# A change to a kernel

A Trainium2 kernel in Tile. Each change is traced through the code before it is run; then its result is given, and at the end why.

## The inputs

From the reference program:

~~~python
D_MODEL = 1024
BATCH = 1
SEQ = 1024
DEPTH = 1
D_MIX = D_MODEL
MLA_HEADS = 4
MLA_NOPE = 128
MLA_ROPE = 64
MLA_V = 128
MLA_WIDTH = MLA_HEADS * MLA_V
Q_LORA = 256
KV_LORA = 128
ROPE_THETA = 10000.0
Q_BLOCK = 128
RW_HEAD = 64
RW_WIDTH = D_MIX - MLA_WIDTH
RW_HEADS = RW_WIDTH // RW_HEAD
W_LORA = 64
A_LORA = 64
RW_GN_EPS = 64e-5
NORM_EPS = 1e-6
MLA_COLS = Q_LORA + KV_LORA + MLA_ROPE
RW_SHIFT_COLS = 3 * RW_WIDTH + W_LORA + A_LORA
GATE_COLS = D_MIX
D_IN = MLA_COLS + RW_SHIFT_COLS + GATE_COLS
kernel_name = 'hymba_mla_rwkv7_sandwich'
_first_inputs = setup_inputs
_narrow_inputs = setup_inputs
~~~

The reference program's inputs, by name, type and shape:

~~~text
x: float32 [1, 1024, 1024]
positions: int32 [1, 1024]
norm_pre_g: float32 [1, 1024]
w_in: float32 [1, 1024, 3136]
mla_q_norm_g: float32 [1, 256]
mla_w_uq: float32 [1, 256, 768]
mla_kv_norm_g: float32 [1, 128]
mla_w_ukv: float32 [1, 128, 1024]
rw_mu: float32 [1, 1664]
rw_w0: float32 [1, 512]
rw_w2: float32 [1, 64, 512]
rw_a0: float32 [1, 512]
rw_a2: float32 [1, 64, 512]
rw_k_k: float32 [1, 512]
rw_k_a: float32 [1, 512]
rw_r_k: float32 [1, 8, 64]
rw_ln_g: float32 [1, 512]
rw_ln_b: float32 [1, 512]
w_out: float32 [1, 1024, 1024]
norm_post_g: float32 [1, 1024]
~~~

## The kernel

This version passes the check below.

~~~python
import contextlib
import math
import concourse.bass as bass
import concourse.tile as tile
from concourse import mybir
F32 = mybir.dt.float32
F32R = mybir.dt.float32r
BF16 = mybir.dt.bfloat16
I32 = mybir.dt.int32
AF = mybir.ActivationFunctionType
ALU = mybir.AluOpType
AX = mybir.AxisListType
PSUM = bass.MemoryType.PSUM
DRAM = bass.MemoryType.DRAM
T = 1024
D = 1024
HALF = 512
CH = 64
NCH = HALF // CH
CO_R, CO_K, CO_V, CO_X, CO_Z = 448, 960, 1472, 1984, 2112
EPS = 1e-6
GN_EPS = 64e-5
LAM = math.exp(-0.5)
SCALE = 192 ** -0.5
V_MU_R, V_MU_K, V_MU_V, V_MU_X = 0, 4, 8, 12
V_W0, V_A0, V_KK, V_KA, V_RK, V_LG, V_LB = 13, 17, 21, 25, 29, 33, 37
V_PRE, V_QG, V_KVG = 41, 49, 51
NV = 52
C_ID, C_MA, C_CA, C_BO, C_CE, C_IF = 0, 128, 256, 384, 512, 640
NC_ = 672
TWO_PI_PARTS = (6.28125, 0.001934051513671875, 1.2552365660667419e-06, 1.5893254712295857e-08)
def hymba_layer(tc, *args):
    with tc.block(name="layer", schedule_with_timeline_sim=True):
        layer(tc, *args)
def layer(tc, x, pos, w_in, w_out, w_uq, w_ukv, vecs, w2, a2, consts, post_g, out):
    nc = tc.nc
    V, S, G, PE, SP = nc.vector, nc.scalar, nc.gpsimd, nc.tensor, nc.sync
    uid = [0]
    def alloc(pool, shape, tag, dt=F32, bufs=None):
        uid[0] += 1
        kw = {} if bufs is None else {"bufs": bufs}
        return pool.tile(list(shape), dt, tag=tag, name=f"{tag}_{uid[0]}", **kw)
    def rstd(ss, scale):
        G.tensor_scalar(ss, ss, scale, EPS, ALU.mult, ALU.add)
        return G.tensor_tensor(ss, ss, mhalf[:, 0:ss.shape[-1]], ALU.pow)
    def bc(ap, shape):
        return ap.to_broadcast(list(shape))
    with tc.tile_pool(name="sb", bufs=1) as cp, \
            tc.tile_pool(name="psum", bufs=2, space=PSUM) as PP, \
            tc.tile_pool(name="dr", bufs=1, space=DRAM) as dp:
        def pj(shape=(128, 512)):
            return alloc(PP, shape, "pj", bufs=4)
        def wk(shape=(128, 512)):
            return alloc(PP, shape, "wk", bufs=2)
        def chp(shape=(128, 512)):
            return alloc(PP, shape, "ch", bufs=2)
        cst = alloc(cp, (128, NC_), "cst")
        vec = alloc(cp, (128, NV), "vec")
        def load_x(t):
            xh = [alloc(cp, (128, 512), tag) for tag in (("v", "sq"), ("sg", "cs"), ("a", "k"), ("kf", "r"))[t % 4]]
            for i in range(2):
                SP.dma_start(xh[i], x[t * 128:(t + 1) * 128, i * 512:(i + 1) * 512])
            return xh
        xs = {t: load_x(t) for t in range(2)}
        SP.dma_start(cst, consts)
        SP.dma_start(vec, vecs)
        ident = cst[:, C_ID:C_ID + 128]
        maskA = cst[:, C_MA:C_MA + 128]
        causal = cst[:, C_CA:C_CA + 128]
        bones = cst[:, C_BO:C_BO + 128]
        center = cst[:, C_CE:C_CE + 128]
        invf = cst[:, C_IF:C_IF + 32]
        epst = alloc(cp, (128, 2), "epst")
        V.memset(epst[:, 0:1], EPS)
        V.memset(epst[:, 1:2], GN_EPS)
        scmask = alloc(cp, (128, NCH * 65), "scmask", BF16)
        G.memset(scmask, 1.0)
        G.memset(scmask[:, 0::65], 0.0)
        mhalf = alloc(cp, (128, 2), "mhalf")
        V.memset(mhalf, -0.5)
        omm = alloc(cp, (128, 13), "omm")
        V.tensor_scalar(omm, vec[:, 0:13], -1.0, 1.0, ALU.mult, ALU.add)
        oka = alloc(cp, (128, 4), "oka")
        V.tensor_scalar(oka, vec[:, V_KA:V_KA + 4], -0.5, 1.0, ALU.mult, ALU.add)
        hka = alloc(cp, (128, 4), "hka")
        V.tensor_scalar_mul(hka, vec[:, V_KA:V_KA + 4], 0.5)
        nkk = alloc(cp, (128, 4), "nkk")
        V.tensor_scalar_mul(nkk, vec[:, V_KK:V_KK + 4], -0.5)
        hwa = alloc(cp, (128, 8), "hwa")
        V.tensor_scalar_mul(hwa, vec[:, V_W0:V_W0 + 8], 0.5)
        hln = vec[:, V_LG:V_LG + 8]
        plast = alloc(cp, (128, 13), "plast")
        V.memset(plast, 0.0)
        id2 = alloc(cp, (128, 64), "id2")
        for r in (slice(0, 64), slice(64, 128)):
            G.tensor_copy(id2[r], ident[r, r])
        Sst = alloc(cp, (128, 4, 64), "Sst")
        V.memset(Sst, 0.0)
        zs = alloc(dp, (D, T), "zs")
        yrw = alloc(dp, (HALF, T), "yrw")
        cTd = alloc(dp, (2, 128, 2, 3, HALF), "cTd")
        bvd = alloc(dp, (2, 4, 128, HALF), "bvd")
        krd = alloc(dp, (2, 128, 4, 64), "krd")
        E = locals()
        ops = recurrence(tc, E)
        ops.update(attention(tc, E))
        done = {}
        for op in " ".join(PROGRAM).split():
            name = op.rstrip("0123456789")
            with contextlib.ExitStack() as stack:
                for first in BEHIND.get(op, "").split():
                    for ins in done[first]:
                        stack.enter_context(tc.issue_after(ins.ins))
                done[op] = ops[name](*(int(i) for i in op[len(name):]))
PROGRAM = (
    "A0 X0 Z00 P00 E00 B Z01 P01 E01 Z02 P02 E02 P03 E03 I0 M0 Z03 Z04 Z05 Y06 A1 F0 C0 N00 G00 N01 G01 T0 X1",
    "P10 Z10 E10 Z11 P11 E11 Z12 P12 E12 P13 E13 I1 F1 C1 N10 G10 N11 G11 M1 Z13 T1 W Z14 Z15 Z16 Z17 U K J Q0",
    "Q1 Q2 Q3 S",
)
BEHIND = {"X0": "A0", "F0": "A1", "Z11": "C0", "K": "F1", "S": "U", "B": "E00"}
def recurrence(tc, E):
    nc = tc.nc
    V, S, G, PE, SP = nc.vector, nc.scalar, nc.gpsimd, nc.tensor, nc.sync
    alloc, bc = E["alloc"], E["bc"]
    vec, omm, oka, hka, nkk, hwa, hln, plast, Sst = (
        E[k] for k in ("vec", "omm", "oka", "hka", "nkk", "hwa", "hln", "plast", "Sst"))
    ident, maskA, bones, center, scmask, id2 = (E[k] for k in ("ident", "maskA", "bones", "center", "scmask", "id2"))
    epst, x, w_in, w2, a2 = (E[k] for k in ("epst", "x", "w_in", "w2", "a2"))
    zs, yrw, cTd, krd, bvd = (E[k] for k in ("zs", "yrw", "cTd", "krd", "bvd"))
    P1, pj, wk, chp = E["cp"], E["pj"], E["wk"], E["chp"]
    def col(c):
        return vec[:, c:c + 1]
    ev = (slice(0, 64), slice(64, 128))
    le = [(l, e) for l in range(2) for e in range(2)]
    uH = alloc(P1, (128, 8, HALF), "uH", F32R)
    uL = alloc(P1, (128, 8, HALF), "uL", F32R)
    def stage_a(h):
        first = None
        for pr in range(2):
            xs = []
            for q in range(2):
                t = h * 4 + pr * 2 + q
                xh = E["xs"].pop(t, None) or E["load_x"](t)
                ss = alloc(P1, (128, 2), "ss1", bufs=4)
                for i in range(2):
                    junk = alloc(P1, (128, 512), "q", BF16)
                    S.activation(junk, xh[i], AF.Square, accum_out=ss[:, i:i + 1])
                G.tensor_tensor(ss[:, 0:1], ss[:, 0:1], ss[:, 1:2], ALU.add)
                norm = E["rstd"](ss[:, 0:1], 1.0 / D)
                for i in range(2):
                    if h:
                        S.activation(xh[i], xh[i], AF.Copy, scale=ss[:, 0:1])
                    else:
                        V.tensor_scalar(xh[i], xh[i], ss[:, 0:1], 1.0, ALU.mult, ALU.mult)
                xs.append(xh)
            for k2 in range(4):
                ps = pj((128, 2, 256))
                for kk in range(2):
                    kb = k2 * 2 + kk
                    for q in range(2):
                        turned = PE.transpose(ps[:, kk, q * 128:(q + 1) * 128], xs[q][kb // 4][:, (kb % 4) * 128:(kb % 4 + 1) * 128], ident)
                for kk in range(2):
                    kb = k2 * 2 + kk
                    sl = slice(pr * 256, pr * 256 + 256)
                    S.activation(uH[:, kb, sl], ps[:, kk], AF.Copy, scale=col(V_PRE + kb))
                    V.scalar_tensor_tensor(uL[:, kb, sl], ps[:, kk], col(V_PRE + kb),
                                           uH[:, kb, sl].bitcast(F32), ALU.mult, ALU.subtract)
            first = first or turned
        return norm, first
    keys = [None]
    def load_w(src, shape):
        wf = alloc(P1, shape, "wf", bufs=3)
        SP.dma_start(wf, src)
        w_ = alloc(P1, (shape[0], 2) + shape[1:], "w", F32R, bufs=2)
        wh, wl = w_[:, 0], w_[:, 1]
        S.copy(wh, wf)
        n = shape[1]
        for i in range(0, n, max(1, n // 4)):
            sl = slice(i, i + max(1, n // 4))
            if shape[2] > 256:
                for j in range(0, shape[2], 224):
                    js = slice(j, j + 224)
                    G.tensor_tensor(wl[:, sl, js], wf[:, sl, js], wh[:, sl, js].bitcast(F32), ALU.subtract)
            else:
                G.tensor_tensor(wl[:, sl], wf[:, sl], wh[:, sl].bitcast(F32), ALU.subtract)
        return wh, wl
    def proj(c0):
        wh, wl = load_w(w_in[:, c0:c0 + 128].rearrange("(k p) n -> p k n", p=128), (128, 8, 128))
        ps = pj()
        n = 0
        for kb in range(8):
            for w_, u_ in ((wh, uH), (wh, uL), (wl, uH)):
                keys[0] = PE.matmul(ps, w_[:, kb], u_[:, kb], start=(n == 0), stop=(n == 23))
                n += 1
        return ps
    def shifted(ps, vi, tag, bufs):
        o = alloc(P1, (128, 512), tag, bufs=bufs)
        S.activation(o, ps, AF.Copy, scale=omm[:, vi:vi + 1])
        V.scalar_tensor_tensor(o[:, 1:512], ps[:, 0:511], col(vi), o[:, 1:512], ALU.mult, ALU.add)
        S.activation(o[:, 0:1], plast[:, vi:vi + 1], AF.Identity, bias=o[:, 0:1], scale=col(vi))
        S.copy(plast[:, vi:vi + 1], ps[:, 511:512])
        return o
    def lora_load():
        lorat = alloc(P1, (128, 4, 512), "lora", F32R)
        lora.update(w=(lorat[:, 0], lorat[:, 1]), a=(lorat[:, 2], lorat[:, 3]))
        for nm, src in (("w", w2), ("a", a2)):
            wf = alloc(P1, (128, 512), "wf", bufs=3)
            SP.dma_start(wf[0:64], src)
            SP.dma_start(wf[64:128], src)
            wh, wl = lora[nm]
            G.tensor_scalar(wh, wf, 1.0, 1.0, ALU.mult, ALU.mult)
            G.tensor_tensor(wl, wf, wh.bitcast(F32), ALU.subtract)
    def lora_in(h):
        px = shifted(proj(CO_X), V_MU_X, "v", 1)
        th = alloc(P1, (128, 512), "sq")
        S.activation(th[0:64], px[0:64], AF.Tanh)
        xw = alloc(P1, (128, 512), "xw", F32R)
        xa = alloc(P1, (128, 512), "xa", F32R)
        V.tensor_copy(xw[0:64], th[0:64])
        V.tensor_tensor(xw[64:128], th[0:64], xw[0:64].bitcast(F32), ALU.subtract)
        V.tensor_copy(xa[64:128], px[64:128])
        V.tensor_tensor(xa[0:64], px[64:128], xa[64:128].bitcast(F32), ALU.subtract)
        xx[h] = xw, xa
    def lora_mm(nm, xx, cb):
        wh, wl = lora[nm]
        ps = pj()
        PE.matmul(ps, wh[:, cb * 128:(cb + 1) * 128], xx, start=True, stop=False)
        PE.matmul(ps, wl[:, cb * 128:(cb + 1) * 128], xx, start=False, stop=True)
        return ps
    def half_tiles(h):
        AB = alloc(P1, (128, 2, 2, NCH, 128), "AB")
        gs = [dict(
            LS=alloc(P1, (128, 2, NCH, 2, 128), "LS", bufs=2),
            BK=alloc(P1, (128, 2, NCH, 2, 64), "BK", bufs=2),
            AB=AB[:, :, g],
            SV=alloc(P1, (128, NCH, 2, 2, 64), "SV", bufs=2),
        ) for g in range(2)]
        return dict(
            g=gs, AB=AB,
            Dg=alloc(P1, (128, 4, NCH), "Dg", bufs=2),
            sa=alloc(E["dp"], (2, 2, 2, 2, NCH, 32, 32), f"sa{h}"),
        )
    def prep(h, xx, cb, gt):
        LS, Dg = gt["g"][cb // 2]["LS"][:, cb % 2], gt["Dg"][:, cb]
        xw, xa = xx
        pk = proj(CO_K + cb * 128) if (h, cb) == (0, 0) else None
        if pk is not None:
            stack = tc.issue_after(keys[0].ins)
        else:
            stack = contextlib.nullcontext()
        with stack:
            pw = lora_mm("w", xw, cb)
        sg = alloc(P1, (128, NCH, 65), "sg")
        G.memset(sg[:, :, 0:1], 0.0)
        S.activation(sg[:, :, 1:65], pw.rearrange("p (c t) -> p c t", t=64), AF.Tanh, bias=hwa[:, cb:cb + 1], scale=0.5)
        G.tensor_scalar(sg[:, :, 1:65], sg[:, :, 1:65], 0.5, 0.5, ALU.mult, ALU.add)
        pa = lora_mm("a", xa, cb)
        a = alloc(P1, (128, 512), "a")
        S.activation(a, pa, AF.Tanh, bias=hwa[:, 4 + cb:5 + cb], scale=0.5)
        cs = alloc(P1, (128, NCH, 65), "cs")
        V.tensor_tensor_scan(cs.rearrange("p c t -> p (c t)"), scmask, sg.rearrange("p c t -> p (c t)"),
                             0.0, ALU.mult, ALU.add)
        Ed = sg
        S.activation(Ed, cs, AF.Exp, scale=-LAM)
        Ei = cs[:, :, 1:65]
        S.activation(Ei, Ei, AF.Exp, scale=LAM)
        V.tensor_copy(Dg, Ed[:, :, 64])
        k = shifted(proj(CO_K + cb * 128) if pk is None else pk, V_MU_K + cb, "k", 1)
        sq = alloc(P1, (128, 512), "sq")
        S.activation(sq, k, AF.Square, scale=col(V_KK + cb))
        kf = alloc(P1, (128, 512), "kf")
        G.tensor_scalar(kf, a, hka[:, cb:cb + 1], oka[:, cb:cb + 1], ALU.mult, ALU.add)
        V.tensor_tensor(kf, k, kf, ALU.mult)
        aE = a
        V.scalar_tensor_tensor(aE.rearrange("p (c t) -> p c t", t=64), a.rearrange("p (c t) -> p c t", t=64), 1.0, Ei,
                               ALU.add, ALU.mult)
        pl = alloc(P1, (128, NCH, 3, 64), "pl")
        k3 = k.rearrange("p (c t) -> p c t", t=64)
        V.scalar_tensor_tensor(pl[:, :, 1], k3, nkk[:, cb:cb + 1], aE.rearrange("p (c t) -> p c t", t=64),
                               ALU.mult, ALU.mult)
        kf3 = kf.rearrange("p (c t) -> p c t", t=64)
        V.tensor_tensor(pl[0:64, :, 2], kf3[0:64], Ei[0:64], ALU.mult)
        V.tensor_tensor(pl[64:128, :, 0], kf3[64:128], Ei[64:128], ALU.mult)
        for e in range(2):
            r = slice(e * 64, e * 64 + 64)
            V.scalar_tensor_tensor(LS[r, :, e, 0:64], k3[r], vec[r, V_KK + cb:V_KK + cb + 1], Ed[r, :, 0:64],
                                   ALU.mult, ALU.mult)
        rr = shifted(proj(CO_R + cb * 128), V_MU_R + cb, "r", 1)
        r3 = rr.rearrange("p (c t) -> p c t", t=64)
        for e in range(2):
            r = slice(e * 64, e * 64 + 64)
            V.tensor_tensor(LS[r, :, e, 64:128], r3[r], Ed[r, :, 1:65], ALU.mult)
        rk = alloc(P1, (128, 512), "q")
        V.scalar_tensor_tensor(rk, rr, col(V_RK + cb), kf, ALU.mult, ALU.mult)
        pss = (wk if (h, cb) == (1, 0) else chp)((128, 4, 2))
        for w_ in range(4):
            PE.matmul(pss[:, w_], sq[:, w_ * 128:(w_ + 1) * 128], bones[:, 0::64], start=True, stop=True)
        rt = alloc(P1, (128, 4, 2), "rt", bufs=2)
        V.tensor_scalar_max(rt, pss, 1e-24)
        V.reciprocal(rt, rt)
        rn = alloc(P1, (128, NCH), "rn", bufs=2)
        for e in range(2):
            for i in range(2):
                S.copy(rn[e * 64:e * 64 + 64, i::2], rt[i * 64:i * 64 + 64, :, e])
        rs = alloc(P1, (128, NCH, 2), "rs", bufs=2)
        G.memset(rs, 1.0)
        G.tensor_copy(rs[0:64, :, 0], rn[0:64])
        G.tensor_copy(rs[64:128, :, 1], rn[64:128])
        mks = []
        for c4 in range(0, NCH, 4):
            mk = alloc(P1, (128, 4, 128), "st", bufs=2)
            for ci in range(4):
                S.activation(mk[:, ci], maskA, AF.Copy, scale=rn[:, c4 + ci:c4 + ci + 1])
            mks.append(mk)
        v = shifted(proj(CO_V + cb * 128), V_MU_V + cb, "v", 1)
        return dict(rs=rs, mks=mks, rk=rk, v=v, pl=pl)
    def units(h, cb, gt, made):
        l = cb % 2
        LS, BK, AB = (gt["g"][cb // 2][k][:, l] for k in ("LS", "BK", "AB"))
        SV, Dg = gt["g"][cb // 2]["SV"][:, :, :, l], gt["Dg"][:, cb]
        rs, mks, rk, v, pl = (made[k] for k in ("rs", "mks", "rk", "v", "pl"))
        pairs = []
        for c4 in range(0, NCH, 4):
            mk = mks[c4 // 4]
            pE = [wk((128, 4, 128)) for _ in range(2)]
            with tc.manual_schedule(engines={PE.engine}):
                for ci in range(4):
                    for e in range(2):
                        pair = PE.matmul(pE[e][:, ci], pl[ev[e], c4 + ci, 1 - e:3 - e].rearrange("p a b -> p (a b)"),
                                  LS[ev[e], c4 + ci, e, :], start=True, stop=True)
            pairs.append(pair)
            for e in range(2):
                r, o = slice(e * 64, e * 64 + 64), slice(64 - e * 64, 128 - e * 64)
                V.tensor_tensor(AB[r, c4:c4 + 4], pE[e][r], mk[r], ALU.mult)
                V.tensor_tensor(LS[o, c4:c4 + 4, e, :], pE[e][o],
                                bc(maskA[o].unsqueeze(1), (64, 4, 128)), ALU.mult)
        dD = alloc(P1, (128, NCH, 64), "r")
        G.tensor_tensor(dD, bc(id2.unsqueeze(1), (128, NCH, 64)), bc(Dg.unsqueeze(2), (128, NCH, 64)), ALU.mult)
        pB = [wk((128, NCH, 64)) for _ in range(2)]
        with tc.manual_schedule(engines={PE.engine}):
            for c in range(NCH):
                for e in range(2):
                    turned = PE.matmul(pB[e][:, c], pl[ev[e], c, 1 - e:3 - e].rearrange("p a b -> p (a b)"), dD[ev[e], c],
                                       start=True, stop=True)
        for e in range(2):
            V.tensor_tensor(BK[:, :, e], pB[e], bc(rs[:, :, e:e + 1], (128, NCH, 64)), ALU.mult)
        for e in range(2):
            for b in range(2):
                p0 = e * 64 + b * 32
                SP.dma_start(gt["sa"][e, b, l, cb // 2].rearrange("c j t -> j c t"),
                             AB[p0:p0 + 32, :, b * 32:b * 32 + 32])
        pb = pj()
        with tc.issue_after(pairs[0].ins) if (h, cb) == (0, 0) else contextlib.nullcontext():
            PE.matmul(pb, bones, rk, start=True, stop=True)
        bv = alloc(P1, (128, 512), "st", bufs=2)
        end = V.tensor_tensor(bv, pb, v, ALU.mult)
        SP.dma_start(bvd[h, cb], bv)
        pv = chp((128, 4, 128))
        for w_ in range(4):
            PE.matmul(pv[:, w_], v[:, w_ * 128:(w_ + 1) * 128], center, start=True, stop=True)
        S.copy(SV[64:128, 0::2, 0, :], pv[0:64, :, 0:64])
        V.tensor_copy(SV[64:128, 1::2, 0, :], pv[64:128, :, 0:64])
        S.copy(SV[0:64, 0::2, 1, :], pv[0:64, :, 64:128])
        V.tensor_copy(SV[0:64, 1::2, 1, :], pv[64:128, :, 64:128])
        return (end,)
    def inverse(h, gt):
        sa = gt["sa"]
        sx = alloc(E["dp"], (2, 2, 2, 2, NCH, 32, 32), f"sx{h}")
        st = alloc(E["dp"], (2, 2, 2, 2, NCH, 32, 32), f"st{h}")
        rows = "e b l g c i j -> (e b l g c) i j"
        XA = alloc(P1, (128, 2, 1024), "XA")
        X = XA[:, 0].rearrange("p (i c) -> p i c", c=32)
        At = XA[:, 1].rearrange("p (i c) -> p i c", c=32)
        SP.dma_start(At, sa.rearrange(rows))
        G.memset(XA[:, 0], 0.0)
        G.memset(XA[:, 0, 0::33], 1.0)
        for j in range(31):
            n, w = 31 - j, j + 1
            tmp = alloc(P1, (128, 256), "tmp")
            t3 = tmp[:, 0:n * w].rearrange("p (n w) -> p n w", w=w)
            V.tensor_tensor(t3, bc(At[:, j, j + 1:32].unsqueeze(2), (128, n, w)),
                            bc(X[:, j, 0:w].unsqueeze(1), (128, n, w)), ALU.mult)
            V.tensor_tensor(X[:, j + 1:32, 0:w], X[:, j + 1:32, 0:w], t3, ALU.add)
        V.tensor_copy(At, X.rearrange("p i c -> p c i"))
        SP.dma_start(sx.rearrange(rows), X)
        SP.dma_start(st.rearrange(rows), At)
        FX = alloc(P1, (128, 2048), "XA")
        X1 = FX[:, 0:1024].rearrange("p (l g c j) -> p l g c j", l=2, g=2, j=32)
        X2T, F = (FX[:, o:o + 512].rearrange("p (g c j) -> p g c j", g=2, j=32) for o in (1024, 1536))
        for e in range(2):
            SP.dma_start(X1[e * 64:e * 64 + 32].rearrange("p l g c j -> p (l g c) j"),
                         sx[e, 0].rearrange("l g c i j -> i (l g c) j"))
        for e, l in ((0, 0), (1, 0), (0, 1), (1, 1)):
            q = (e * 2 + l) * 32
            SP.dma_start(X2T[q:q + 32].rearrange("p g c j -> p (g c) j"), st[e, 1, l].rearrange("g c i j -> i (g c) j"))
        for b in range(2):
            for e in range(2):
                p0 = e * 64 + b * 32
                SP.dma_start(gt["AB"][p0:p0 + 32, :, :, :, b * 32:b * 32 + 32].rearrange("p l g c j -> p (l g c) j"),
                             st[e, b].rearrange("l g c i j -> i (l g c) j"))
        gt["XF"] = X1, X2T, F
    def finish(h, gt):
        X1, X2T, F = gt["XF"]
        for g in range(2):
            AB = gt["g"][g]["AB"]
            pF = chp((128, NCH, 32))
            for c in range(NCH):
                for l, e in le:
                    q = (e * 2 + l) * 32
                    r = slice(e * 64, e * 64 + 32)
                    PE.matmul(pF[q:q + 32, c], AB[r, l, c, 32:64], X1[r, l, g, c], start=True, stop=True)
            V.tensor_copy(F[:, g], pF)
            for l in range(2):
                pG = chp((128, NCH, 32))
                for c in range(NCH):
                    for e in range(2):
                        q = slice((e * 2 + l) * 32, (e * 2 + l) * 32 + 32)
                        PE.matmul(pG[e * 64:e * 64 + 32, c], F[q, g, c], X2T[q, g, c], start=True, stop=True)
                ends = (V.tensor_copy(AB[0:32, l, :, 32:64], pG[0:32]), S.copy(AB[64:96, l, :, 32:64], pG[64:96]))
        return ends
    def chain(h, gt):
        for g in range(2):
            for e in range(2):
                G.tensor_copy(gt["g"][g]["SV"][ev[e], 0, e], Sst[ev[e], 2 * g:2 * g + 2])
        parts = [tuple(gt["g"][g][k] for k in ("LS", "BK", "AB", "SV")) +
                 (Sst[:, 2 * g:2 * g + 2], gt["Dg"][:, 2 * g:2 * g + 2]) for g in range(2)]
        for c in range(NCH):
            pY = wk((128, 2, 2, 64))
            pcs = [chp((128, 3, 2, 64)) for _ in range(2)]
            Rs = [alloc(P1, (128, 2, 64), "Rs", bufs=2) for _ in range(2)]
            SD = [alloc(P1, (128, 2, 64), "SD", bufs=2) for _ in range(2)]
            for (LS, BK, AB, SV, St, Dg), pc, R_, D_ in zip(parts, pcs, Rs, SD):
                for l, e in le:
                    PE.matmul(pc[ev[e], 0, l], LS[:, l, c, e, 0:64], SV[:, c, e, l], start=(l == 0), stop=False,
                              skip_group_check=True)
                S.copy(R_, pc[:, 0])
                for e in range(2):
                    G.tensor_tensor(D_[ev[e]], SV[ev[e], c, e], bc(Dg[ev[e], :, c:c + 1], (64, 2, 64)), ALU.mult)
            for g, (LS, BK, AB, SV, St, Dg) in enumerate(parts):
                for l, e in le:
                    PE.matmul(pY[ev[e], g, l], LS[:, l, c, e, 64:128], SV[:, c, e, l], start=(g == 0 and l == 0), stop=False,
                              skip_group_check=True)
            for (LS, BK, AB, SV, St, Dg), pc, R_ in zip(parts, pcs, Rs):
                for l, e in le:
                    PE.matmul(pc[ev[e], 1, l], AB[ev[e], l, c, 0:64], R_[ev[e], l], start=False, stop=False,
                              skip_group_check=True)
                S.copy(SV[ev[0], c, 0], pc[ev[0], 1])
                V.tensor_copy(SV[ev[1], c, 1], pc[ev[1], 1])
            for (LS, BK, AB, SV, St, Dg), pc, D_ in zip(parts, pcs, SD):
                for l, e in le:
                    PE.matmul(pc[ev[e], 2, l], BK[:, l, c, e], SV[:, c, e, l], start=False, stop=True, skip_group_check=True)
                for e in range(2):
                    dst = SV[ev[e], c + 1, e] if c + 1 < NCH else St[ev[e]]
                    V.tensor_tensor(dst, pc[ev[e], 2], D_[ev[e]], ALU.add)
            for g, (LS, BK, AB, SV, St, Dg) in enumerate(parts):
                for l, e in le:
                    end = PE.matmul(pY[ev[e], g, l], AB[ev[e], l, c, 64:128], SV[ev[e], c, e, l], start=False,
                                    stop=True, skip_group_check=True)
            for g in range(2):
                S.copy(parts[g][3][:, c, 0], pY[:, g])
        return (end,)
    def group_norm(h, g, gt):
        y, sq = gt["g"][g]["SV"][:, :, 0], gt["g"][g]["SV"][:, :, 1]
        ss = alloc(P1, (128, NCH, 2), "gss", bufs=2)
        for c4 in range(0, NCH, 4):
            cs = slice(c4, c4 + 4)
            S.activation(sq[:, cs], y[:, cs], AF.Square)
            V.tensor_reduce(ss[:, cs], sq[:, cs], axis=AX.X, op=ALU.add)
        G.tensor_scalar(ss, ss, 1.0 / 64, GN_EPS, ALU.mult, ALU.add)
        G.tensor_tensor(ss, ss, bc(E["mhalf"][:, 0:1].unsqueeze(2), (128, NCH, 2)), ALU.pow)
        for c4 in range(0, NCH, 4):
            cs = slice(c4, c4 + 4)
            V.tensor_tensor(y[:, cs], y[:, cs], bc(ss[:, cs].unsqueeze(3), (128, 4, 2, 64)), ALU.mult)
        for l in range(2):
            for e in range(2):
                SP.dma_start(sq[ev[l], :, e], bvd[h, 2 * g + l, ev[e]].rearrange("p (c t) -> p c t", t=64))
    def outputs(h, g, gt):
        SV = gt["g"][g]["SV"]
        pT = [chp((128, NCH, 64)) for _ in range(2)]
        with tc.manual_schedule(engines={PE.engine}):
            for c in range(NCH):
                for e in range(2):
                    PE.transpose(pT[e][:, c], SV[ev[e], c, 0].rearrange("p l v -> p (l v)"), ident[ev[e], ev[e]])
        for e in range(2):
            o = SV[:, :, 1, e]
            V.scalar_tensor_tensor(o, pT[e], hln[:, 2 * g + e:2 * g + e + 1], o, ALU.mult, ALU.add)
            b = (2 * g + e) * 128
            SP.dma_start(yrw[b:b + 128, h * HALF:(h + 1) * HALF].rearrange("p (c t) -> p c t", t=64), o)
    def mla_in(h):
        pss = [pj((128, 448)) for _ in range(4)]
        for k2 in range(4):
            wh, wl = load_w(w_in[k2 * 256:(k2 + 1) * 256, 0:448].rearrange("(k p) n -> p k n", p=128), (128, 2, 448))
            for t in range(4):
                tk = slice(t * 128, (t + 1) * 128)
                for kk in range(2):
                    kb = k2 * 2 + kk
                    PE.matmul(pss[t], uH[:, kb, tk], wh[:, kk], start=(kb == 0), stop=False, skip_group_check=True)
                    PE.matmul(pss[t], uH[:, kb, tk], wl[:, kk], start=False, stop=False, skip_group_check=True)
                    PE.matmul(pss[t], uL[:, kb, tk], wh[:, kk], start=False, stop=(kb == 7), skip_group_check=True)
        cqs = []
        for t in range(4):
            cq = alloc(P1, (128, 384), "cq", bufs=4)
            kr = alloc(P1, (128, 64), "kr", bufs=2)
            ss = alloc(P1, (128, 2), "mss", bufs=4)
            junk = alloc(P1, (128, 1024), "q", BF16)
            S.activation(junk[:, 0:256], pss[t][:, 0:256], AF.Square, accum_out=ss[:, 0:1])
            S.activation(junk[:, 256:384], pss[t][:, 256:384], AF.Square, accum_out=ss[:, 1:2])
            S.copy(kr, pss[t][:, 384:448])
            S.copy(cq, pss[t][:, 0:384])
            SP.dma_start(krd[h, :, t], kr)
            G.tensor_scalar(ss[:, 0:1], ss[:, 0:1], 0.5, 1.0, ALU.mult, ALU.mult)
            E["rstd"](ss, 1.0 / 128)
            cqs.append((cq, ss))
        return cqs
    def mla_tail(h, cqs):
        for t, (cq, ss) in enumerate(cqs):
            S.activation(cq[:, 0:256], cq[:, 0:256], AF.Copy, scale=ss[:, 0:1])
            S.activation(cq[:, 256:384], cq[:, 256:384], AF.Copy, scale=ss[:, 1:2])
            ps = pj((128, 3, 128))
            for b in range(3):
                PE.transpose(ps[:, b], cq[:, b * 128:(b + 1) * 128], ident)
            cT = cq.rearrange("p (b t) -> p b t", t=128)
            cL = alloc(P1, (128, 3, 128), (("xw", "xa", "q", "st"), ("kf", "r", "sq", "v"))[h][t], bufs=2 if (h, t) == (0, 3) else None)
            S.copy(cT.bitcast(F32R), ps)
            V.tensor_tensor(cL.bitcast(F32R), ps, cT, ALU.subtract)
            tk = slice(t * 128, (t + 1) * 128)
            SP.dma_start(cTd[h, :, 0, :, tk], cT)
            SP.dma_start(cTd[h, :, 1, :, tk], cL)
    def zgate(h, b0, b1):
        for b in range(b0, b1):
            ps = proj(CO_Z + b * 128)
            zt = alloc(P1, (128, 512), "st", bufs=2)
            S.activation(zt, ps, AF.Silu)
            SP.dma_start(zs[b * 128:(b + 1) * 128, h * HALF:(h + 1) * HALF], zt)
    def zgate2(h, b0):
        ws = [load_w(w_in[:, CO_Z + b * 128:CO_Z + b * 128 + 128].rearrange("(k p) n -> p k n", p=128), (128, 8, 128))
              for b in (b0, b0 + 1)]
        pss = [pj(), pj()]
        for i in range(2):
            tk = slice(i * 256, i * 256 + 256)
            for (wh, wl), ps in zip(ws, pss):
                n = 0
                for kb in range(8):
                    for w_, u_ in ((wh, uH), (wh, uL), (wl, uH)):
                        PE.matmul(ps[:, tk], w_[:, kb], u_[:, kb, tk], start=(n == 0), stop=(n == 23))
                        n += 1
        for b, ps in zip((b0, b0 + 1), pss):
            zt = alloc(P1, (128, 512), "st", bufs=2)
            S.activation(zt, ps, AF.Silu)
            SP.dma_start(zs[b * 128:(b + 1) * 128, h * HALF:(h + 1) * HALF], zt)
    lora, xx, gts, cqs, made = {}, {}, {}, {}, {}
    def op_a(h):
        return stage_a(h)
    def op_x(h):
        if h == 0:
            lora_load()
        lora_in(h)
    def op_p(h, cb):
        if cb == 0:
            gts[h] = half_tiles(h)
        made[h, cb] = prep(h, xx[h], cb, gts[h])
    def op_e(h, cb):
        return units(h, cb, gts[h], made[h, cb])
    def op_m(h):
        cqs[h] = mla_in(h)
    return {
        "A": op_a, "X": op_x, "P": op_p, "M": op_m, "T": lambda h: mla_tail(h, cqs[h]),
        "E": op_e, "I": lambda h: inverse(h, gts[h]), "F": lambda h: finish(h, gts[h]), "C": lambda h: chain(h, gts[h]),
        "N": lambda h, g: group_norm(h, g, gts[h]), "G": lambda h, g: outputs(h, g, gts[h]), "Z": lambda h, b: zgate(h, b, b + 1),
        "Y": zgate2,
    }
def attention(tc, E):
    nc = tc.nc
    V, S, G, PE, SP = nc.vector, nc.scalar, nc.gpsimd, nc.tensor, nc.sync
    alloc, bc = E["alloc"], E["bc"]
    hln, epst, ident, causal, invf, vec = (E[k] for k in ("hln", "epst", "ident", "causal", "invf", "vec"))
    x, pos, w_out, w_uq, w_ukv, post_g, out = (E[k] for k in ("x", "pos", "w_out", "w_uq", "w_ukv", "post_g", "out"))
    zs, yrw, cTd, krd = (E[k] for k in ("zs", "yrw", "cTd", "krd"))
    P2, pj, wk, chp = E["cp"], E["pj"], E["wk"], E["chp"]
    def split(dst_h, dst_l, src, eng_h=None, eng_l=None):
        if eng_h is S:
            S.copy(dst_h, src)
        else:
            G.tensor_scalar(dst_h, src, 1.0, 1.0, ALU.mult, ALU.mult)
        (eng_l or V).tensor_tensor(dst_l, src, dst_h.bitcast(F32), ALU.subtract)
    def scaled(dst_h, dst_l, src, c):
        G.tensor_scalar(src, src, vec[:, c:c + 1], 1.0, ALU.mult, ALU.mult)
        S.copy(dst_h, src)
        G.tensor_tensor(dst_l, src, dst_h.bitcast(F32), ALU.subtract)
    identr = causalr = sint = cost = None
    cqH = cqL = ckH = ckL = uqH = uqL = ukH = ukL = krT = None
    def op_b():
        nonlocal identr, causalr, sint, cost
        identr = alloc(P2, (128, 128), "identr", F32R)
        causalr = alloc(P2, (128, 128), "causalr", F32R)
        S.copy(identr, ident)
        S.copy(causalr, causal)
        posi = alloc(P2, (128, 8), "posi", I32)
        SP.dma_start(posi, pos)
        posf = alloc(P2, (128, 8), "posf")
        V.tensor_copy(posf, posi)
        tab = alloc(P2, (128, 2, 8, 32), "tab")
        ak = alloc(P2, (128, 2, 8, 32), "XA")
        ang, kq = ak[:, 0], ak[:, 1]
        sint, cost = tab[:, 0], tab[:, 1]
        for t in range(8):
            V.tensor_scalar_mul(ang[:, t], invf, posf[:, t:t + 1])
        MAGIC = 12582912.0
        V.tensor_scalar_mul(kq, ang, 1.0 / (2 * math.pi))
        V.tensor_scalar_add(kq, kq, MAGIC)
        V.tensor_scalar_add(kq, kq, -MAGIC)
        for part in TWO_PI_PARTS:
            V.scalar_tensor_tensor(ang, kq, -part, ang, ALU.mult, ALU.add)
        def wrap(dst, src, off):
            V.tensor_scalar_add(dst, src, off)
            V.tensor_scalar(kq, dst, math.pi, -2 * math.pi, ALU.is_gt, ALU.mult)
            V.tensor_tensor(dst, dst, kq, ALU.add)
            V.tensor_scalar(kq, dst, -math.pi, 2 * math.pi, ALU.is_lt, ALU.mult)
            V.tensor_tensor(dst, dst, kq, ALU.add)
            V.tensor_scalar(dst, dst, 3.1415925, -3.1415925, ALU.min, ALU.max)
            S.activation(dst, dst, AF.Sin)
        wrap(sint, ang, 0.0)
        wrap(cost, ang, math.pi / 2)
    def op_w():
        nonlocal uqH, uqL
        uqH = alloc(P2, (128, 2, 768), "pl", F32R)
        uqL = alloc(P2, (128, 2, 768), "lora", F32R)
        for kb in range(2):
            for i in range(2):
                sl = slice(i * 384, (i + 1) * 384)
                wf = alloc(P2, (128, 384), "cq", bufs=4)
                SP.dma_start(wf, w_uq[kb * 128:(kb + 1) * 128, sl])
                scaled(uqH[:, kb, sl], uqL[:, kb, sl], wf, V_QG + kb)
    def op_u():
        nonlocal cqH, cqL, ckH, ckL, ukH, ukL
        cqt = alloc(P2, (128, 2, 2, T), "uH", F32R)
        kvt = alloc(P2, (128, 4, T), "uL", F32R)
        cqH, cqL, ckH, ckL, ukH, ukL = cqt[:, 0], cqt[:, 1], kvt[:, 0], kvt[:, 1], kvt[:, 2], kvt[:, 3]
        for h in range(2):
            sl = slice(h * HALF, (h + 1) * HALF)
            for p_, (c_, k_) in enumerate(((cqH, ckH), (cqL, ckL))):
                G.dma_start(c_[:, :, sl], cTd[h, :, p_, 0:2])
                G.dma_start(k_[:, sl], cTd[h, :, p_, 2])
        for i in range(4):
            sl = slice(i * 256, (i + 1) * 256)
            wf = alloc(P2, (128, 256), "cq", bufs=4)
            end = SP.dma_start(wf, w_ukv[:, sl])
            scaled(ukH[:, sl], ukL[:, sl], wf, V_KVG)
        return (end,)
    def op_k():
        nonlocal krT
        krt = alloc(P2, (128, 8, 64), "a")
        for h in range(2):
            SP.dma_start(krt[:, h * 4:h * 4 + 4], krd[h])
        kro = alloc(P2, (128, 8, 64), "k")
        rope(kro, krt, cost, sint)
        kh = alloc(P2, (128, 8, 64), "kf")
        krT = alloc(P2, (128, 2, T), "XA", F32R)
        S.copy(kh.bitcast(F32R), kro)
        V.tensor_tensor(kro, kro, kh, ALU.subtract)
        for p_, src in enumerate((kh, kro)):
            for t4 in range(2):
                ps = pj((64, 512))
                for t in range(4):
                    PE.transpose(ps[:, t * 128:(t + 1) * 128], src[:, t4 * 4 + t], ident)
                S.copy(krT[0:64, p_, t4 * 512:(t4 + 1) * 512], ps)
                V.tensor_copy(krT[64:128, p_, t4 * 512:(t4 + 1) * 512], ps)
    def rope(dst, src, cs, sn):
        tt = alloc(P2, (128, 512), "xw")
        t1, t2 = (tt[:, i * 256:i * 256 + 256] for i in range(2))
        if len(src.shape) == 4:
            t1, t2 = (t_.rearrange("p (u h c) -> p u h c", u=src.shape[1], c=32) for t_ in (t1, t2))
        else:
            t1, t2 = (t_.rearrange("p (h c) -> p h c", c=32) for t_ in (t1, t2))
        for d0, s0, s1, op in ((0, 0, 32, ALU.subtract), (32, 32, 0, ALU.add)):
            V.tensor_tensor(t1, src[..., s0:s0 + 32], cs, ALU.mult)
            V.tensor_tensor(t2, src[..., s1:s1 + 32], sn, ALU.mult)
            V.tensor_tensor(dst[..., d0:d0 + 32], t1, t2, op)
    qrT = {}
    def op_q(t2):
        uqr_h = uqH.rearrange("p k (h c) -> p k h c", c=192)
        uqr_l = uqL.rearrange("p k (h c) -> p k h c", c=192)
        ps = pj((128, 2, 4, 64))
        for u in range(2):
            t = t2 * 2 + u
            tk = slice(t * 128, (t + 1) * 128)
            n = 0
            for kb in range(2):
                for l_, r_ in ((cqH, uqr_h), (cqH, uqr_l), (cqL, uqr_h)):
                    PE.matmul(ps[:, u], l_[:, kb, tk], r_[:, kb, :, 128:192], start=(n == 0), stop=(n == 5))
                    n += 1
        if t2 == 0:
            for hd, tags in enumerate((("a", "sq"), ("k", "sg"), ("kf", "r"), ("cs", "v"))):
                qrT[hd] = [alloc(P2, (128, 512), tag, F32R) for tag in tags]
        qo = alloc(P2, (128, 8, 64), "xa")
        cs_, sn_ = (bc(x_[:, t2 * 2:t2 * 2 + 2].unsqueeze(2), (128, 2, 4, 32)) for x_ in (cost, sint))
        rope(qo.rearrange("p (u h) c -> p u h c", h=4), ps, cs_, sn_)
        qs = alloc(P2, (128, 8, 2, 64), "wf", bufs=3)
        S.activation(qs[:, :, 0].bitcast(F32R), qo, AF.Copy, scale=-SCALE)
        V.scalar_tensor_tensor(qs[:, :, 1], qo, -SCALE, qs[:, :, 0], ALU.mult, ALU.subtract)
        for u in range(2):
            pt = pj((128, 4, 128))
            t = t2 * 2 + u
            for hd in range(4):
                PE.transpose(pt[:, hd], qs[:, u * 4 + hd].rearrange("p d c -> p (d c)"), ident)
            for hd in range(4):
                S.copy(qrT[hd][t // 4][:, (t % 4) * 128:(t % 4) * 128 + 128], pt[:, hd])
    yT = []
    def project(hd):
        if hd % 2:
            qk = alloc(P2, (128, 2, 2, T), "LS", F32R, bufs=2)
            qT, kT = qk[:, 0], qk[:, 1]
        else:
            qT, kT = (alloc(P2, (128, 2, T), "w", F32R, bufs=2) for _ in range(2))
        c0 = hd * 192
        for t2 in range(2):
            sl = slice(t2 * 512, (t2 + 1) * 512)
            ps = pj()
            n = 0
            for kb in range(2):
                for l_, r_ in ((uqH, cqH), (uqH, cqL), (uqL, cqH)):
                    PE.matmul(ps, l_[:, kb, c0:c0 + 128], r_[:, kb, sl], start=(n == 0), stop=(n == 5))
                    n += 1
            S.activation(qT[:, 0, sl], ps, AF.Copy, scale=-SCALE)
            V.scalar_tensor_tensor(qT[:, 1, sl], ps, -SCALE, qT[:, 0, sl].bitcast(F32), ALU.mult, ALU.subtract)
            ps = pj()
            k0 = hd * 256
            for n, (l_, r_) in enumerate(((ukH, ckH), (ukH, ckL), (ukL, ckH))):
                PE.matmul(ps, l_[:, k0:k0 + 128], r_[:, sl], start=(n == 0), stop=(n == 2))
            S.copy(kT[:, 0, sl], ps)
            V.tensor_tensor(kT[:, 1, sl], ps, kT[:, 0, sl].bitcast(F32), ALU.subtract)
        return qT, kT
    vts = {}
    def values(hd):
        vt = alloc(P2, (128, 2, 2, 8, 128), "LS", F32R, bufs=2)
        for e in range(2):
            vts[hd + e] = vt[:, e, 0], vt[:, e, 1]
        vH, vL = (u_.rearrange("p (h c) -> p h c", c=256)[:, hd:hd + 2, 128:256] for u_ in (ukH, ukL))
        for t2 in range(4):
            ps = pj((128, 2, 2, 128))
            for t in range(2):
                tk = slice(t2 * 256 + t * 128, t2 * 256 + (t + 1) * 128)
                for n, (l_, r_) in enumerate(((ckH, vH), (ckH, vL), (ckL, vH))):
                    PE.matmul(ps[:, t], l_[:, tk], r_, start=(n == 0), stop=(n == 2))
            for e in range(2):
                hi, lo = (v_[:, t2 * 2:t2 * 2 + 2] for v_ in vts[hd + e])
                S.copy(hi, ps[:, :, e])
                V.tensor_tensor(lo, ps[:, :, e], hi.bitcast(F32), ALU.subtract)
    def scores(hd, i, qkv):
        qT, kT = qkv
        e = (i + 1) * 128
        tk = slice(i * 128, e)
        qr = qrT[hd][i // 4][:, (i % 4) * 128:(i % 4) * 128 + 128]
        mx = alloc(P2, (128, 2), "mx", bufs=4)
        sm = alloc(P2, (128, 2), "sm", bufs=4)
        parts = []
        for n5, b0 in enumerate(range(0, e, 512)):
            b1 = min(e, b0 + 512)
            ks = slice(b0, b1)
            sc = pj()
            parts.append((sc, b0, b1))
            s_ = sc[:, 0:b1 - b0]
            for n, (l_, r_) in enumerate((
                    (qT[:, 0, tk], kT[:, 0, ks]), (qT[:, 0, tk], kT[:, 1, ks]), (qT[:, 1, tk], kT[:, 0, ks]),
                    (qr, krT[:, 0, ks]), (qr, krT[:, 1, ks]))):
                PE.matmul(s_, l_, r_, start=(n == 0), stop=(n == 4 and b1 < e))
            if b1 == e:
                PE.matmul(sc[:, e - 128 - b0:e - b0], identr, causalr, start=False, stop=True)
            V.tensor_reduce(mx[:, n5:n5 + 1], s_, axis=AX.X, op=ALU.min)
        if len(parts) > 1:
            V.tensor_tensor(mx[:, 0:1], mx[:, 0:1], mx[:, 1:2], ALU.min)
        pr = alloc(P2, (128, T), "wf", bufs=3)
        for n5, (sc, b0, b1) in enumerate(parts):
            S.activation(pr[:, b0:b1], sc[:, 0:b1 - b0], AF.Exp, bias=mx[:, 0:1], scale=-1.0, accum_out=sm[:, n5:n5 + 1])
        if len(parts) > 1:
            V.tensor_tensor(sm[:, 0:1], sm[:, 0:1], sm[:, 1:2], ALU.add)
        V.reciprocal(sm[:, 0:1], sm[:, 0:1])
        G.tensor_scalar(pr[:, 0:e], pr[:, 0:e], sm[:, 0:1], 1.0, ALU.mult, ALU.mult)
        return pr
    def turn(i, pr, PH, PL):
        for b0 in range(0, i + 1, 4):
            nb = min(4, i + 1 - b0)
            pt = wk((128, 4, 128))
            for j in range(nb):
                PE.transpose(pt[:, j], pr[:, (b0 + j) * 128:(b0 + j + 1) * 128], ident)
            o = slice((i % 2) * 128, (i % 2) * 128 + 128)
            S.copy(PH[:, b0:b0 + nb, o], pt[:, 0:nb])
            V.tensor_tensor(PL[:, b0:b0 + nb, o], pt[:, 0:nb], PH[:, b0:b0 + nb, o].bitcast(F32), ALU.subtract)
    def mix(hd, g, vt, PH, PL):
        py = chp((128, 256))
        nk = 2 * g + 2
        for j in range(nk):
            o = slice(128, 256) if j == nk - 1 else slice(0, 256)
            for n, (l_, r_) in enumerate(((vt[0][:, j], PH[:, j, o]), (vt[0][:, j], PL[:, j, o]), (vt[1][:, j], PH[:, j, o]))):
                PE.matmul(py[:, o], l_, r_, start=(j == 0 and n == 0), stop=(j == nk - 1 and n == 2),
                          skip_group_check=True)
        zt = alloc(P2, (128, 256), "st", bufs=2)
        tk = slice(g * 256, (g + 1) * 256)
        SP.dma_start(zt, zs[hd * 128:(hd + 1) * 128, tk])
        if not yT:
            yT.extend(alloc(P2, (128, 2, T), "SV", bufs=2) for _ in range(2))
        V.tensor_tensor(yT[hd // 2][:, hd % 2, tk], py, zt, ALU.mult)
    wo = {}
    def load_wo(kb0, n, tag, bufs, *engs):
        w_ = alloc(P2, (128, n, 2, D), tag, F32R, bufs=bufs)
        for kk in range(n):
            kb = kb0 + kk
            wf = alloc(P2, (128, D), ("pl", "lora")[kb % 2])
            SP.dma_start(wf, w_out[kb * 128:kb * 128 + 128])
            for i in range(2):
                sl = slice(i * 512, (i + 1) * 512)
                split(w_[:, kk, 0, sl], w_[:, kk, 1, sl], wf[:, sl], S, engs[i])
            wo[kb] = (w_[:, kk, 0], w_[:, kk, 1])
    lows = []
    def rw_in(t):
        tk = slice(t * 128, (t + 1) * 128)
        yw = alloc(P2, (128, 4, 128), ("q", "k")[t % 2])
        SP.dma_start(yw, yrw[:, tk].rearrange("(c p) t -> p c t", p=128))
        zw = alloc(P2, (128, 4, 128), ("xw", "xa")[t % 2])
        SP.dma_start(zw, zs[HALF:, tk].rearrange("(c p) t -> p c t", p=128))
        for cb in range(4):
            V.scalar_tensor_tensor(yw[:, cb], yw[:, cb], hln[:, 4 + cb:5 + cb], zw[:, cb], ALU.add, ALU.mult)
        w_ = lows[0][:, t % 2, 0:4].rearrange("p a (b c) -> p (a b c)", c=128).rearrange("p (a b c) -> p a b c", a=2, c=128)
        split(w_[:, 0], w_[:, 1], yw, S, G)
        return w_
    def mla_part(t):
        w_ = alloc(P2, (128, 2, 4, 128), "BK", F32R, bufs=2)
        for i in range(2):
            hs = slice(i * 2, i * 2 + 2)
            split(w_[:, 0, hs], w_[:, 1, hs], yT[i][:, :, t * 128:t * 128 + 128], S, G)
        return w_
    def out_mm(po, w_, k0):
        for nb in range(2):
            ns = slice(nb * 512, (nb + 1) * 512)
            for k in range(4):
                oH, oL = wo[(4 if k0 == 0 else 0) + k]
                for n, (l_, r_) in enumerate(((w_[:, 0, k], oH), (w_[:, 0, k], oL), (w_[:, 1, k], oH))):
                    PE.matmul(po[nb], l_, r_[:, ns], start=(k0 == 0 and k == 0 and n == 0),
                              stop=(k0 == 4 and k == 3 and n == 2), skip_group_check=True)
    qkv = [None] * 4
    def op_j():
        qkv[0] = project(0)
    def op_s():
        prs, pp = {}, {}
        lows.append(alloc(P2, (128, 2, 8, 256), "AB", F32R))
        D1, D2 = 2, 3
        for n in range(32 + D2):
            if n == 3:
                values(0)
            if n < 32:
                hd, i = divmod(n, 8)
                prs[n] = scores(hd, i, qkv[hd])
                if i == 4 and hd < 3:
                    qkv[hd + 1] = project(hd + 1)
            if 0 <= n - D1 < 32:
                hd, i = divmod(n - D1, 8)
                if i % 2 == 0:
                    pp[hd, i // 2] = (alloc(P2, (128, 8, 256), "BK", F32R, bufs=2),
                                      lows[0][:, i // 2 % 2])
                turn(i, prs.pop(n - D1), *pp[hd, i // 2])
            if 0 <= n - D2 < 32 and (n - D2) % 2:
                hd, i = divmod(n - D2, 8)
                if n - D2 == 17:
                    values(2)
                mix(hd, i // 2, vts[hd], *pp.pop((hd, i // 2)))
            if n == 22:
                load_wo(4, 2, "uH", 1, G, G)
            if n == 25:
                load_wo(6, 2, "uL", 1, G, G)
            if n in (28, 30):
                load_wo(n // 2 - 12, 1, "w", 2, G, G)
        load_wo(0, 2, "LS", 2, V, G)
        last = alloc(P2, (128, 4, D), "LS", bufs=2)
        pg, *rows = (last[:, i] for i in range(4))
        SP.dma_start(pg, post_g.partition_broadcast(128))
        for t in range(8):
            tk = slice(t * 128, (t + 1) * 128)
            po = [pj(), pj()]
            out_mm(po, rw_in(t), 0)
            out_mm(po, mla_part(t), 4)
            xr = alloc(P2, (128, D), "wf", bufs=3)
            SP.dma_start(xr, x[tk, :])
            ss = alloc(P2, (128, 2), "oss", bufs=2)
            o = rows[t % 3]
            for nb in range(2):
                ns = slice(nb * 512, (nb + 1) * 512)
                junk = alloc(P2, (128, 512), "cq", BF16, bufs=4)
                S.activation(junk, po[nb], AF.Square, accum_out=ss[:, nb:nb + 1])
                V.tensor_tensor(o[:, ns], po[nb], pg[:, ns], ALU.mult)
            V.tensor_tensor(ss[:, 0:1], ss[:, 0:1], ss[:, 1:2], ALU.add)
            S.activation(ss[:, 0:1], ss[:, 0:1], AF.Sqrt, bias=epst[:, 0:1], scale=1.0 / D)
            V.reciprocal(ss[:, 0:1], ss[:, 0:1])
            for nb in range(2):
                ns = slice(nb * 512, (nb + 1) * 512)
                V.scalar_tensor_tensor(o[:, ns], o[:, ns], ss[:, 0:1], xr[:, ns], ALU.mult, ALU.add)
                SP.dma_start(out[tk, ns], o[:, ns])
    return {"B": op_b, "W": op_w, "U": op_u, "K": op_k, "J": op_j, "Q": op_q, "S": op_s}
INV_FREQ = [
    1.0, 0.7498942017555237, 0.5623413324356079, 0.4216965138912201, 0.3162277638912201, 0.23713737726211548,
    0.17782793939113617, 0.1333521455526352, 0.10000000149011612, 0.0749894231557846, 0.05623413249850273,
    0.04216964915394783, 0.03162277489900589, 0.023713737726211548, 0.017782794311642647, 0.013335213996469975,
    0.009999999776482582, 0.007498942315578461, 0.005623413249850273, 0.0042169648222625256, 0.003162277629598975,
    0.0023713738191872835, 0.0017782794311642647, 0.0013335214462131262, 0.0010000000474974513, 0.0007498941849917173,
    0.000562341301701963, 0.0004216965171508491, 0.0003162277571391314, 0.00023713737027719617, 0.00017782794020604342,
    0.0001333521504420787]
def _constants():
    import numpy as np
    c = np.zeros((128, NC_), np.float32)
    p = np.arange(128)
    c[:, C_ID:C_ID + 128] = np.eye(128)
    j, t = (p % 64)[:, None], np.arange(64)[None, :]
    c[:, C_MA:C_MA + 64] = j < t
    c[:, C_MA + 64:C_MA + 128] = j <= t
    c[:, C_CA:C_CA + 128] = np.where(p[:, None] >= p[None, :], 0.0, 1e30)
    same = (p[:, None] // 64) == (p[None, :] // 64)
    c[:, C_BO:C_BO + 128] = same
    c[:, C_CE:C_CE + 128] = np.eye(128) - same / 64.0
    c[:, C_IF:C_IF + 32] = np.array(INV_FREQ, np.float32)[None, :]
    return c
def _arrays(inputs):
    import numpy as np
    g = {k: np.asarray(v) for k, v in inputs.items()}
    def cols(v):
        return np.asarray(v).reshape(-1, 128).T
    perm = np.arange(HALF).reshape(2, 2, 2, 64).transpose(0, 2, 1, 3).reshape(-1)
    mu = g["rw_mu"][0]
    w_in, w_out = (np.array(g[k][0]) for k in ("w_in", "w_out"))
    w_in[:, CO_Z + HALF:] = w_in[:, CO_Z + HALF + perm]
    w_out[HALF:] = w_out[HALF + perm]
    vecs = np.concatenate([
        cols(mu[0:512]), cols(mu[512:1024]), cols(mu[1024:1536]), cols(mu[1536:1664]),
        cols(g["rw_w0"][0]), cols(g["rw_a0"][0]), cols(g["rw_k_k"][0]), cols(g["rw_k_a"][0]),
        cols(g["rw_r_k"][0]), cols(g["rw_ln_g"][0][perm]), cols(g["rw_ln_b"][0][perm]),
        cols(g["norm_pre_g"][0]), cols(g["mla_q_norm_g"][0]), cols(g["mla_kv_norm_g"][0])], axis=1)
    return {
        "x": g["x"][0], "pos": g["positions"].reshape(8, 128).T, "w_in": w_in, "w_out": w_out,
        "w_uq": g["mla_w_uq"][0], "w_ukv": g["mla_w_ukv"][0], "vecs": vecs, "w2": g["rw_w2"][0], "a2": g["rw_a2"][0],
        "consts": _constants(), "post_g": g["norm_post_g"][0],
    }
def kernel(**inputs):
    import numpy as _np
    import concourse.bacc as _bacc
    import concourse.tile as _tile
    from concourse import mybir as _mybir
    from concourse.bass_utils import run_bass_kernel_spmd as _run
    nc = _bacc.Bacc("TRN2", target_bir_lowering=False, num_devices=1)
    arrays, args = {}, []
    for name, a in _arrays(inputs).items():
        a = _np.ascontiguousarray(a)
        arrays[f"in_{name}_dram"] = a
        args.append(nc.dram_tensor(f"in_{name}_dram", a.shape, _mybir.dt.from_np(a.dtype), kind="ExternalInput").ap())
    o = nc.dram_tensor("out_0_dram", (T, D), _mybir.dt.float32, kind="ExternalOutput").ap()
    with _tile.TileContext(nc) as tc:
        hymba_layer(tc, *args, o)
    r = _run(nc, [arrays], core_ids=[0])
    return r.results[0]["out_0_dram"].reshape(1, T, D)
~~~

## The check

Each version is built for the chip and then run in the instruction-level simulator with its race detector on. The run must end, and the outputs must be finite and agree with the reference within bounds. A version can fail by a data race, a semaphore race, a deadlock, NaN or inf, wrong values, a read of memory that it has not written, or a refusal by the build. The simulator fills memory that was never written with NaN and refuses most reads of bytes that still belong to an earlier tile. Tile gives a tile its slot at its first write; tiles of one tag take their slots in the order in which the code first writes them, while other ready work may be reordered; a deadlock over slots is found when the kernel is built.

## Change 1, to the kernel above

~~~diff
--- before.py
+++ after.py
@@ -401,22 +401,23 @@
         gt["XF"] = X1, X2T, F
     def finish(h, gt):
         X1, X2T, F = gt["XF"]
+        pF = chp((128, 2, NCH, 32))
         for g in range(2):
-            AB = gt["g"][g]["AB"]
-            pF = chp((128, NCH, 32))
             for c in range(NCH):
                 for l, e in le:
                     q = (e * 2 + l) * 32
                     r = slice(e * 64, e * 64 + 32)
-                    PE.matmul(pF[q:q + 32, c], AB[r, l, c, 32:64], X1[r, l, g, c], start=True, stop=True)
-            V.tensor_copy(F[:, g], pF)
-            for l in range(2):
-                pG = chp((128, NCH, 32))
+                    PE.matmul(pF[q:q + 32, g, c], gt["g"][g]["AB"][r, l, c, 32:64], X1[r, l, g, c], start=True, stop=True)
+        V.tensor_copy(F, pF)
+        for l in range(2):
+            AB = gt["AB"][:, l]
+            pG = chp((128, 2, NCH, 32))
+            for g in range(2):
                 for c in range(NCH):
                     for e in range(2):
                         q = slice((e * 2 + l) * 32, (e * 2 + l) * 32 + 32)
-                        PE.matmul(pG[e * 64:e * 64 + 32, c], F[q, g, c], X2T[q, g, c], start=True, stop=True)
-                ends = (V.tensor_copy(AB[0:32, l, :, 32:64], pG[0:32]), S.copy(AB[64:96, l, :, 32:64], pG[64:96]))
+                        PE.matmul(pG[e * 64:e * 64 + 32, g, c], F[q, g, c], X2T[q, g, c], start=True, stop=True)
+            ends = (V.tensor_copy(AB[0:32, :, :, 32:64], pG[0:32]), S.copy(AB[64:96, :, :, 32:64], pG[64:96]))
         return ends
     def chain(h, gt):
         for g in range(2):
~~~

### Trace

1. The diff has one hunk, in `finish`.
- `pF`, tag "ch" (bufs=2, PSUM), moves out of the `g` loop and grows from (128, 8, 32) to (128, 2, 8, 32); its matmuls write `pF[q:q+32, g, c]` and read `gt["g"][g]["AB"]` directly.
- Two copies `F[:, g] <- pF` become one copy `F <- pF`.
- The second stage swaps loops: `l` outer, `g` inner; `AB` is now `gt["AB"][:, l]`; `pG` grows to (128, 2, 8, 32).
- The final copies write `AB[0:32, :, :, 32:64]` and `AB[64:96, :, :, 32:64]`; four pairs become two. No semaphore is written by hand.

2. PSUM space. NCH = 512 // 64 = 8. New `pF` and `pG`: 2 × 8 × 32 × 4 B = 2048 B per partition, exactly one bank. The tag's default shape `chp(shape=(128, 512))` and `pT = chp((128, NCH, 64))` are 2048 B already. Banks: pj 4 + wk 2 + ch 2 = 8, unchanged. Last matmul output: g=1, c=7 at element 256 + 224 = 480, ending at 512, inside the bank.

3. Slots of "ch". Before, one call allocated pF, pG, pG, pF, pG, pG. Now it allocates pF, pG(l=0), pG(l=1). `pF` is released after `V.tensor_copy(F, pF)`. pG(l=0) takes the other slot, pG(l=1) takes the slot of `pF`. Does the copy need anything that waits on a later "ch" tile? It needs only the 64 `pF` matmuls, which read `AB` and `X1`, both filled by `inverse` and `units`, earlier in PROGRAM. At most two tiles are live, so no cycle forms. Hoisting the `chp` call changes nothing, since the slot comes at first write and `pF` is the first tile written in both versions.

4. Shapes of the first stage. `AB = alloc(P1, (128, 2, 2, NCH, 128), "AB")` and `AB=AB[:, :, g]` give the axes (p, l, g, c, j); `inverse` confirms with `"p l g c j -> p (l g c) j"`. So `gt["g"][g]["AB"][r, l, c, 32:64]` is the same 32×32 operand as before. With `le` = (0,0), (0,1), (1,0), (1,1) as (l, e): q = 0, 64, 32, 96 and r starts at 0, 64, 0, 64. First trip g=0, c=0 writes columns 0:32 on all four quadrants; middle trip g=0, c=7 columns 224:256; g=1, c=0 columns 256:288; last 480:512. All 128 partitions × 512 columns are written before the copy reads them.

5. Do more `start=True` matmuls in one bank destroy earlier results? The Trainium skill, "PSUM — Partial Sum Buffer", states that the first-matmul flag clears the written-bits of the bank and quadrant, not the data. Every matmul here has `start=True, stop=True`, so each overwrites its own 32 columns and none accumulates. The g=0 half keeps its data while g=1 is written; cleared bits matter only to a later accumulating matmul, and this function has none.

6. Row tiles in one bank. The same page warns that two TensorE writes from different row tiles of one tiling mode into one bank and quadrant collide. In `pF`, quadrant q=0 and q=32 are always fed from row 0, q=64 and q=96 from row 64, for both g. Each quadrant has one row tile across the whole tile. In `pG` for l=0: e=0 reads q=0:32 and writes partitions 0:32, e=1 reads 64:96 and writes 64:96. For l=1: rows 32 and 96 write partitions 0:32 and 64:96. Merging over `g` keeps `l` fixed per tile, so each quadrant of one `pG` still has one row tile; merging over `l` would have mixed rows 0 and 32 in quadrant 0, and the diff does not do that. Neighbours across tiles: pG(l=1), row 32 into quadrant 0, reuses the bank of `pF` (row 0), but only after the VectorE copy has read all of `pF`, which follows completion of those matmuls. pG(l=0) and pG(l=1) are live in different slots, hence different banks.

7. The copy `V.tensor_copy(F, pF)`. `F` is `FX[:, 1536:2048].rearrange("p (g c j) -> p g c j", g=2, j=32)`, shape (128, 2, 8, 32), equal to `pF`. One PSUM input, fp32, SBUF output, VectorE: legal. It writes `FX` columns 1536:2048, disjoint from `X1` (0:1024) and `X2T` (1024:1536). `F[q, g, c]` for both g is written by this single instruction before the first `pG` matmul reads it, a dependency Tile tracks.

8. Second-stage operands. `F[q, g, c]` and `X2T[q, g, c]` have unchanged indices. `X2T` is loaded for q = 0, 64, 32, 96 over all `(g c)`, so every quadrant read is written. The output moves from `pG[.., c]` to `pG[.., g, c]`; partitions 32:64 and 96:128 stay unwritten and are not read, since the copies take `pG[0:32]` and `pG[64:96]`.

9. New name `AB = gt["AB"][:, l]`. `half_tiles` returns `g=gs, AB=AB`, so the key exists. Axes are (p, g, c, j); `AB[0:32, :, :, 32:64]` has shape (32, 2, 8, 32), matching `pG[0:32]`. Address check: l=0, g=1, c=7 lands at element 1024 + 896 + 32 = 1952; the old form `AB[:, :, 1][0:32, 0, 7, 32:64]` gives the same 1952. For l=1, g=0, c=0: 2048 + 32 = 2080 in both. The free pattern has three dims with steps 1024, 128, 1, within the four-dim operand layout that the Trainium skill, "SBUF — State Buffer", describes, and no step reaches the row of 4096 elements.

10. In-place hazard on `AB`. The first stage reads `AB[r, l, c, 32:64]` with r = 0:32 and 64:96, the very bytes the last copies overwrite. Is any overwritten before it is read? All `pF` matmuls, both g and both l, now come before every copy in program order, and the data chain pF, F, pG, copy enforces it. The original values written by `units` are therefore consumed first. The DMA writes of `inverse` at columns 32:64 go to p0 = 32 and 96 (b=1), partitions the copies leave alone.

11. The two final copies read one bank from VectorE (partitions 0:32) and ScalarE (64:96): different quadrants, which step 5's page measures as clean. The removed blocks carried no hand-written waits.

12. `ends` is still a pair of instructions from the last trip (l=1). `BEHIND` has `"K": "F1"`, which loops over `done["F1"]` and takes `ins.ins`; both objects exist. `op_k` needs `krd`, `tab` and tags "a", "k", "kf", "xw", "XA", "pj"; "XA" already waits for the release of `FX`, and the final copies depend on nothing in K, so the edge closes no cycle.

13. Weighing. No fault was found in space, slots, coverage, indexing or row tiles, and each output element is the same single product as before. The riskiest new access is the shared `pG` bank across both `g`, closed by `q = slice((e * 2 + l) * 32, ...)`, which does not depend on `g`. A residual risk is a changed schedule exposing a slot cycle elsewhere; no printed line shows one. The version is expected to pass.

Verdict before the run: it passes the check (chance of passing: 91 in 100).

### Result

The version passed the check. It also gave the right result on a Trainium2 chip.

## Why change 1 passed

A near version failed with a data race:

~~~text
PsumBankConflict: PSUM bank conflict (core 0): PE WRITE(ch_346_2160) and the earlier PE WRITE(ch_346_2160) both use PSUM bank 5, partitions 0-31, and nothing orders them: the earlier instruction is PE instruction #979 and engine PE is only synchronized with PE instructions through #948. PSUM collision: two Tensor Engine matmuls from different row tiles (stationary operands at SBUF partitions 0 and 32, tiling mode 32x32) write the same PSUM bank quadrant (partitions 0-31 and 0-31) without ordering. The PE array runs different row tiles of one tiling mode concurrently; on trn2 this is NRT error 1004 (PSUM_COLLISION) at 4 or more fp32 columns per matmul and silently wrong sums at 1-2 columns.
[cut]
~~~

From that version to this one:

~~~diff
--- before.py
+++ after.py
@@ -410,12 +410,12 @@
                     PE.matmul(pF[q:q + 32, g, c], gt["g"][g]["AB"][r, l, c, 32:64], X1[r, l, g, c], start=True, stop=True)
         V.tensor_copy(F, pF)
-        for g in range(2):
-            AB = gt["g"][g]["AB"]
+        for l in range(2):
+            AB = gt["AB"][:, l]
             pG = chp((128, 2, NCH, 32))
-            for l in range(2):
+            for g in range(2):
                 for c in range(NCH):
                     for e in range(2):
                         q = slice((e * 2 + l) * 32, (e * 2 + l) * 32 + 32)
-                        PE.matmul(pG[e * 64:e * 64 + 32, l, c], F[q, g, c], X2T[q, g, c], start=True, stop=True)
+                        PE.matmul(pG[e * 64:e * 64 + 32, g, c], F[q, g, c], X2T[q, g, c], start=True, stop=True)
             ends = (V.tensor_copy(AB[0:32, :, :, 32:64], pG[0:32]), S.copy(AB[64:96, :, :, 32:64], pG[64:96]))
         return ends
~~~

The place most open to failure is the merged `pG` tile: it fills one 2048 B bank and takes 32 matmuls with no wait between them. The deciding rule comes from the Trainium skill, "PSUM — Partial Sum Buffer", and the message agrees with it: two TensorE writes from different row tiles of one tiling mode into one bank quadrant collide unless ordered. The row tile is set by `q = slice((e * 2 + l) * 32, ...)`, the quadrant by `pG[e * 64:e * 64 + 32, ...]`.

The near version allocates `pG` under `for g in range(2)` and loops `l` inside. For e=0, l=0 reads `F` from partition 0 and l=1 from partition 32, both writing partitions 0:32 of one bank. That fits the message: stationary operands at partitions 0 and 32, partitions 0-31, one tile `ch_346_2160`, likely `pG`. Disjoint columns do not help, since the rule is per bank and quadrant.

This version allocates `pG` under `for l in range(2)`, so `q` depends on `e` alone within a tile: l=0 uses rows 0 and 64, l=1 rows 32 and 96, each into its own quadrant. The original kernel was protected the same way, with one `pG` per `l`. In `pF`, quadrants 0 and 32 take row 0, quadrants 64 and 96 row 64.

The trace in hindsight. The forecast was right. Step 6 decided it: merging over `g` keeps `l` fixed per `pG` tile, and it named the alternative, rows 0 and 32 mixed in quadrant 0, which is the conflict the near version's run reports. The pass settles the doubt in step 13 about a slot cycle under a changed schedule, and the reliance in steps 3, 7 and 12 on Tile's slot release and dependency tracking, which rested on builder behaviour not printed in the kernel. The chip run gave the right result as well.

To carry over. When several small matmul outputs are merged into one PSUM tile, list for each 32-partition output quadrant the start partitions of the operands that feed it. Merge over a loop index that leaves that start partition unchanged, and keep different row tiles of one tiling mode in separate tiles or separate quadrants unless their writes are ordered.
